# A change to a kernel

A Trainium2 kernel in Tile. Each change is traced through the code before it is run; then its result is given, and at the end why.

## The inputs

From the reference program:

~~~python
D_MODEL = 1024
BATCH = 1
SEQ = 1024
DEPTH = 1
D_MIX = D_MODEL
D_MLSTM = D_MIX // 2
D_SSM = D_MIX - D_MLSTM
MLSTM_HEADS = 4
MLSTM_DV = D_MLSTM // MLSTM_HEADS
MLSTM_DQK = MLSTM_DV // 2
MLSTM_CHUNK = 128
QK_CONV = 5
SSM_GROUP = 16
SSM_GROUPS = D_SSM // SSM_GROUP
SSM_STATE = 64
D_FF = 2816
N_SUB = 3
DEEP_ALPHA = (2.0 * DEPTH) ** 0.25
DEEP_BETA = (8.0 * DEPTH) ** -0.25
LN_EPS = 1e-5
F_BIAS_LO = 3.0
F_BIAS_HI = 6.0
LOG_STEP_MIN = math.log(1e-3)
LOG_STEP_MAX = math.log(1e-1)
Q_COLS = MLSTM_HEADS * MLSTM_DQK
K_COLS = MLSTM_HEADS * MLSTM_DQK
V_COLS = D_MLSTM
O_COLS = D_MLSTM
IG_COLS = 2 * MLSTM_HEADS
FG_COLS = 2 * MLSTM_HEADS
U_COLS = D_SSM
SPLIT_POINTS = (Q_COLS, Q_COLS + K_COLS, Q_COLS + K_COLS + V_COLS,
                Q_COLS + K_COLS + V_COLS + O_COLS,
                Q_COLS + K_COLS + V_COLS + O_COLS + IG_COLS,
                Q_COLS + K_COLS + V_COLS + O_COLS + IG_COLS + FG_COLS)
_first_inputs = setup_inputs
~~~

The reference program's inputs, by name, type and shape:

~~~text
x: float32 [1, 1024, 1024]
c: float32 [1, 1024]
w_ada: float32 [1, 1024, 9216]
b_ada: float32 [1, 9216]
ffn1_w_up: float32 [1, 1024, 5632]
ffn1_w_down: float32 [1, 2816, 1024]
ln1_g: float32 [1, 1024]
ln1_b: float32 [1, 1024]
w_in: float32 [1, 1024, 2064]
b_in: float32 [1, 2064]
qk_conv_w: float32 [1, 5, 512]
qk_conv_b: float32 [1, 512]
mlstm_norm_g: float32 [1, 512]
ssm_lam_re: float32 [1, 2, 32, 64]
ssm_lam_im: float32 [1, 2, 32, 64]
ssm_log_step: float32 [1, 2, 32]
ssm_b_re: float32 [1, 32, 64, 16]
ssm_b_im: float32 [1, 32, 64, 16]
ssm_c_re: float32 [1, 2, 32, 16, 64]
ssm_c_im: float32 [1, 2, 32, 16, 64]
ssm_d: float32 [1, 512]
ssm_glu_w: float32 [1, 512, 512]
ssm_glu_b: float32 [1, 512]
ssm_norm_g: float32 [1, 512]
w_out: float32 [1, 1024, 1024]
ln2_g: float32 [1, 1024]
ln2_b: float32 [1, 1024]
ffn2_w_up: float32 [1, 1024, 5632]
ffn2_w_down: float32 [1, 2816, 1024]
ln3_g: float32 [1, 1024]
ln3_b: float32 [1, 1024]
~~~

## The kernel

This version passes the check below. Parts that the changes do not touch are left out, as marked.

~~~python
import math
from contextlib import ExitStack
import concourse.bass as bass
import concourse.tile as tile
from concourse import mybir
F32 = mybir.dt.float32
F32R = mybir.dt.float32r
I32 = mybir.dt.int32
AF = mybir.ActivationFunctionType
OP = mybir.AluOpType
AX = mybir.AxisListType
PSUM = bass.MemoryType.PSUM
DRAM = bass.MemoryType.DRAM
D = 1024
S = 1024
# ... lines 16 to 31 left out
def mm3(nc, out, ah, al, bh, bl, first, last, more=False):
# ... lines 33 to 188 left out
class Stream:
# ... lines 190 to 194 left out
    def add(self, src, n, uses=1):
# ... lines 196 to 207 left out
        K, V = self.K, self.K.nc.any
# ... lines 209 to 230 left out
    def add_left(self, a11, a12, a21, a22, p, kept, hold):
        src = {"a11": a11, "a12": a12, "a21": a21, "a22": a22}
        names = {5: ("a21", "a22"), 6: ("a11",), 3: ("a12",), 1: (), 7: ("a21",), 2: ("a12",), 4: ("a22",)}[p]
        load = () if hold and p in (7, 2, 4) else names
        def fn(c):
            V, r = self.K.nc.any, dict(zip(load, self.raws.pop(c)))
# ... lines 237 to 259 left out
        self.chunks.append((tuple(src[n] for n in load), 512, fn))
# ... lines 261 to 270 left out
    def load(self, lim):
        while self.nl <= min(lim, len(self.chunks) - 1):
            srcs, n, _ = self.chunks[self.nl]
            if self.nl > self.ns and self.K.slots + len(srcs) > NSLOT - 1:
                break
            rs = []
            for src in srcs:
                r = self.K.S()
                self.K.nc.sync.dma_start(r[:, :n], src)
                rs.append(r)
            self.raws[self.nl] = rs
            self.nl += 1
    def ensure(self, c):
        while self.ns <= min(c + AHEAD_SPLIT, len(self.chunks) - 1):
            if self.ns > c and self.K.slots + SPARE > NSLOT:
                break
            self.load(self.ns)
            self.chunks[self.ns][2](self.ns)
            self.ns += 1
        self.load(c + AHEAD_SPLIT + AHEAD_LOAD)
# ... lines 291 to 309 left out
class Kern:
    def __init__(self, ctx, tc, I, O, phases=("ffn1", "mixer", "ffn2")):
        self.tc, self.nc, self.I, self.O, self.phases = tc, Clock(self, tc.nc), I, O, phases
        self.slots, self.tight, self.empty = 0, False, [0.0] * NSLOT
        ctx.enter_context(tc.manual_schedule())
        per = ctx.enter_context(tc.tile_pool(name="per", bufs=1))
        self.sb = ctx.enter_context(tc.tile_pool(name="sb", bufs=1))
        self.ps = ctx.enter_context(tc.tile_pool(name="ps", bufs=1, space=PSUM))
        dr = ctx.enter_context(tc.tile_pool(name="dram", bufs=1, space=DRAM))
# ... lines 319 to 323 left out
        self.R = [[None, None] for _ in range(KD)]
        self.Mh = [[None, None] for _ in range(KD)]
        self.Ml = [[None, None] for _ in range(KD)]
        self.ident = per.tile([128, 128], F32, name="ident")
        self.meanw = per.tile([128, 128], F32, name="meanw")
        self.one = per.tile([128, 1], F32, name="one")
        self.vec = per.tile([128, sum(w for _, w in VECS)], F32, name="vec")
# ... lines 331 to 343 left out
        self.Wd = dr.tile([8, 2, 128, 512], F32, name="Wd")
# ... lines 345 to 355 left out
    def S(self, shape=(128, 512), dt=F32):
        t = self.sb.tile(list(shape), dt, name="s", tag="s", bufs=NSLOT)
        return Ref(t, Slot(self, t.tensor.name))
# ... lines 359 to 363 left out
    def bank(self, hold=False):
# ... lines 365 to 416 left out
    def refill(self, lane):
        nc = self.nc
        for _ in range(8):
# ... lines 420 to 462 left out
    def settle(self, lane):
        for b in [b for b, hold in lane.banks.items() if not hold and b in self.live]:
            if not any(b in op.r or b in op.w for op in lane.q if not callable(op)):
                self.give(b)
                del lane.banks[b]
# ... lines 468 to 483 left out
    def run_jobs(self):
        jobs, st = self.jobs, self.st
        np_ = 0
        for i, j in enumerate(jobs):
# ... lines 488 to 496 left out
            for _ in j.run():
                self.pump()
    def consts(self):
        nc, I = self.nc, self.I
# ... lines 501 to 514 left out
    def ada(self, js):
        nc = self.nc
        todo = [(j, y) for j in js for y in range(2)]
        def load(j, y):
            return [self.ada_load(j, 4 * y + x) for x in range(4)]
        nxt = load(*todo[0])
# ... lines 521 to 529 left out
        for i, (j, y) in enumerate(todo):
            w, nxt = nxt, load(*todo[i + 1]) if i + 1 < len(todo) else None
            yield
            pb = self.bank()
            for x in range(4):
                for kc in range(KD):
                    c = slice(kc % 4 * 32, kc % 4 * 32 + 32)
                    nc.tensor.matmul(pb[c, x * 128:x * 128 + 128], self.cpad[:, kc, :], w[x][kc // 4][:, kc % 4, :],
                                     start=x == 0 and kc < 4, stop=x == 3 and kc >= 4)
            del w
# ... lines 540 to 547 left out
            del acc
# ... lines 549 to 557 left out
        V = self.nc.vector
        s1 = self.Gp[sub]
        V.tensor_scalar(s1, self.mod(sub, 1), 1.0, None, op0=OP.add)
        V.tensor_tensor(self.Bp[sub], s1, self.v[b], op=OP.mult)
        V.tensor_tensor(self.Bp[sub], self.Bp[sub], self.mod(sub, 0), op=OP.add)
        V.tensor_tensor(s1, s1, self.v[g], op=OP.mult)
# ... lines 564 to 568 left out
    def rsqrt(self, y, v, t):
        V = self.nc.vector
        V.tensor_scalar(y.bitcast(I32), v.bitcast(I32), -0.5, 1597463007.0, op0=OP.mult, op1=OP.add)
        for _ in range(3):
# ... lines 573 to 575 left out
    def ln(self, h, g, b, sub, flag):
        nc = self.nc
        V, A, n = nc.vector, nc.any, HT
# ... lines 579 to 591 left out
        V.tensor_tensor(s0, s0, s1, op=OP.add)
        nc.tensor.matmul(pm, self.meanw, s0, start=True, stop=True)
        del s0, s1
# ... lines 595 to 612 left out
        del q, x, sq
# ... lines 614 to 621 left out
        for k in range(KD):
# ... lines 623 to 626 left out
            del m
# ... lines 628 to 638 left out
    def up_jobs(self, w_up, f0, n, sub, skip=0, afirst=0, drains=((), ()), halves=(0, 1)):
# ... lines 640 to 646 left out
        def job(i, u, h, cs):
            def run():
                pt = self.bank()
                ws = [st.get(c) for c in cs]
                for k in range(KD):
                    wh, wl = ws[k // 4]
                    c = slice((k % 4) * 128, (k % 4 + 1) * 128)
# ... lines 654 to 682 left out
    def hidden(self, sub, f, h, x):
        nc, V = self.nc, self.nc.any
# ... lines 685 to 698 left out
        t1, t2, t4 = (self.S() for _ in range(3))
        V.tensor_tensor(t1, b12, b11, op=OP.subtract)
        put(5, t1)
        V.tensor_tensor(t2, b22, t1, op=OP.subtract)
        put(6, t2)
        V.tensor_tensor(b12, b22, b12, op=OP.subtract)
        put(7, b12)
        V.tensor_tensor(t4, b21, t2, op=OP.subtract)
        put(4, t4)
    def tokens_mix(self, sub):
        nc = self.nc
        V = nc.any
        yield from self.wait(("m", sub, 0), ("m", sub, 1))
        T = self.T = [[None] * 4 for _ in range(4)]
# ... lines 713 to 726 left out
    def pair_jobs(self, w_up, f, sub):
        nc, st = self.nc, self.st
        V = nc.vector
# ... lines 730 to 733 left out
        bank = {}
# ... lines 735 to 767 left out
        def job(p):
            def run():
# ... lines 770 to 776 left out
                for k in range(4):
                    c = slice(k * 128, (k + 1) * 128)
                    rh, rl = right(p, k)
                    mm3(nc, b, wh[:, c], wl[:, c], rh, rl, p in opens and k == 0, k == 3, p not in opens)
                    if f == NF - 1:
                        del rh, rl
# ... lines 783 to 792 left out
    def down_jobs(self, w, rows, x, sub, passes, drain=(), after=None, fetch=None):
# ... lines 794 to 807 left out
        for pi, units in enumerate(passes):
            banks = {}
            new, last = halves([units]) - halves(passes[:pi]), halves([units]) - halves(passes[pi + 1:])
            ys = sorted({k // 4 for k, _ in units})
            for i, kt in enumerate(rows):
# ... lines 813 to 817 left out
                def run(i=i, units=units, banks=banks, ys=ys, last=last, pi=pi):
# ... lines 819 to 825 left out
                    for un in units:
                        k, hh = un
                        wh, wl = ws[k // 4]
                        cc = slice(k % 4 * 128, k % 4 * 128 + 128)
                        mm3(nc, banks[un], wh[:, cc], wl[:, cc], *hsp[i, hh], i == 0, i == n - 1)
                        yield
                    for hh in last:
                        del hsp[i, hh]
# ... lines 834 to 868 left out
    def drop_m(self):
        self.Mh, self.Ml = ([[None, None] for _ in range(KD)] for _ in range(2))
# ... lines 871 to 878 left out
    def product_jobs(self, w, n, sub, src, post):
        nc, st = self.nc, self.st
        V = nc.vector
        kept = [{} for _ in range(n)]
# ... lines 883 to 906 left out
        def job(p, i, wc, tc, banks):
            def run():
                if i == 0:
                    self.room(4)
                    banks.extend(self.bank() for _ in range(4))
# ... lines 912 to 917 left out
                for m in range(4):
                    cc = slice(m * 128, m * 128 + 128)
# ... lines 920 to 939 left out
    def add_to(self, sub, k, h, x, cs=slice(0, HT)):
# ... lines 941 to 960 left out
    def end_jobs(self, w, rows, sub):
        nc, st = self.nc, self.st
        hc, wc = {}, {}
        def load(i, h):
            hc[i, h] = st.add(self.Hd[i][:, h * HT:(h + 1) * HT], 512, 4)
            if h == 0:
                for y in range(2):
                    wc[i, y] = st.add_gated(w[i * 128:(i + 1) * 128, 512 * y:512 * y + 512], y, S // 128)
            return len(st.chunks) - 1
        for t in range(S // 128):
            h, ts = self.tok(t)
            if t % 4 == 0:
                last = {i: load(i, h) for i in rows}
            banks = []
            for i in rows:
                def run(t=t, h=h, ts=ts, i=i, banks=banks):
                    if i == rows[0]:
                        n = 2 if t == S // 128 - 1 else 4
                        self.room(n)
                        banks.extend(self.bank() for _ in range(n))
# ... lines 981 to 995 left out
    def end_ln(self, t, banks):
        nc = self.nc
        V = nc.vector
# ... lines 999 to 1001 left out
        xs = [self.S() for _ in range(2)]
# ... lines 1003 to 1030 left out
    def start_jobs(self):
# ... lines 1032 to 1034 left out
        def job(k):
            def run():
# ... lines 1037 to 1043 left out
                del self.x0[k, 0], self.x0[k, 1]
# ... lines 1045 to 1054 left out
    def start_loads(self):
        nc, I = self.nc, self.I
        for k in range(KD):
            self.ld[1, k] = self.ada_load(1, k)
            self.mark(("ld", 1, k))
            x = self.xs[k] = [self.S() for _ in range(2)]
# ... lines 1061 to 1065 left out
            del x, r
# ... lines 1067 to 1071 left out
    def start_mods(self):
        nc = self.nc
        V = nc.vector
# ... lines 1075 to 1077 left out
        todo = [(1, [k]) for k in range(KD)] + [(0, list(range(KD))[slice(*x)]) for x in START_G]
        for j, ks in todo:
# ... lines 1080 to 1082 left out
            if n == 1:
# ... lines 1084 to 1095 left out
                del x
            else:
                pa = self.bank()
                for x, k in enumerate(ks):
                    w = self.ld.pop((j, k))
                    for kc in range(KD):
                        c = slice(kc % 4 * 32, kc % 4 * 32 + 32)
# ... lines 1103 to 1114 left out
            del w, acc
# ... lines 1116 to 1125 left out
    def start_w(self):
        nc = self.nc
        for k in range(KD):
# ... lines 1129 to 1133 left out
            del r, wh, wl
            self.mark(("w", k))
            yield
    def start_m(self):
        nc = self.nc
        pb = None
        for h in range(2):
            for k in range(KD):
                yield from self.wait(("g", 0, k), ("s", k))
                if h == 0:
# ... lines 1144 to 1147 left out
                    del r
# ... lines 1149 to 1158 left out
                del x
# ... lines 1160 to 1170 left out
    def s5_gen(self):
        nc, I = self.nc, self.I
        V, P = nc.vector, nc.gpsimd
        G = 32
        pk = [self.S([128, 16, G]) for _ in range(2)]
# ... lines 1176 to 1180 left out
        def load_bc(q):
            bc = self.S([128, 4, 8, 16])
            gs = slice(q * 8, (q + 1) * 8)
            for d in range(2):
                for c, n in enumerate(("b_re", "b_im")):
                    nc.sync.dma_start(bc[d * 64:(d + 1) * 64, c], I[n][:, gs])
            for c, n in enumerate(("c_re", "c_im")):
                nc.sync.dma_start(bc[:, 2 + c], I[n][:, gs])
# ... lines 1189 to 1211 left out
        V.tensor_tensor(lrs, lr, step, op=OP.mult)
        exp(mag, lrs)
        yield
        V.tensor_tensor(a0, li, step, op=OP.mult)
# ... lines 1216 to 1219 left out
        r2, b0, b1 = t(), t(), t()
        bi = t().bitcast(I32)
        V.tensor_scalar(bi, a1.bitcast(I32), 1, None, op0=OP.bitwise_and)
        V.tensor_copy(b0, bi)
        V.tensor_scalar(bi, a1.bitcast(I32), 2, None, op0=OP.bitwise_and)
        V.tensor_copy(b1, bi)
        V.tensor_scalar(b1, b1, -1.0, 1.0, op0=OP.mult, op1=OP.add)
        yield
        V.tensor_tensor(r2, a0, a0, op=OP.mult)
        V.tensor_scalar(a2, r2, 1.0 / 362880.0, -1.0 / 5040.0, op0=OP.mult, op1=OP.add)
        for c in (1.0 / 120.0, -1.0 / 6.0):
            V.tensor_tensor(a2, a2, r2, op=OP.mult)
            V.tensor_scalar(a2, a2, c, None, op0=OP.add)
        V.tensor_tensor(a2, a2, r2, op=OP.mult)
        V.tensor_tensor(a2, a2, a0, op=OP.mult)
        V.tensor_tensor(a2, a2, a0, op=OP.add)
        V.tensor_scalar(a3, r2, -1.0 / 3628800.0, 1.0 / 40320.0, op0=OP.mult, op1=OP.add)
        for c in (-1.0 / 720.0, 1.0 / 24.0, -0.5, 1.0):
            V.tensor_tensor(a3, a3, r2, op=OP.mult)
            V.tensor_scalar(a3, a3, c, None, op0=OP.add)
        yield
        V.tensor_tensor(a1, a3, a2, op=OP.subtract)
        V.tensor_tensor(a1, a1, b0, op=OP.mult)
        V.tensor_tensor(sn, a2, a1, op=OP.add)
        V.tensor_tensor(sn, sn, b1, op=OP.mult)
        V.tensor_tensor(cs, a3, a1, op=OP.subtract)
        V.tensor_scalar(b0, b0, -2.0, 1.0, op0=OP.mult, op1=OP.add)
        V.tensor_tensor(b1, b1, b0, op=OP.mult)
        V.tensor_tensor(cs, cs, b1, op=OP.mult)
        yield
        abr, abi, cfr, cfi = t(), t(), t(), t()
        V.tensor_tensor(abr, mag, cs, op=OP.mult)
        V.tensor_tensor(abi, mag, sn, op=OP.mult)
        V.tensor_scalar(a0, abr, -1.0, None, op0=OP.add)
        V.tensor_tensor(a1, lr, lr, op=OP.mult)
        V.tensor_tensor(a2, li, li, op=OP.mult)
        V.tensor_tensor(a1, a1, a2, op=OP.add)
        V.reciprocal(a3, a1)
        V.tensor_tensor(a1, a0, lr, op=OP.mult)
        V.tensor_tensor(a2, abi, li, op=OP.mult)
        V.tensor_tensor(a1, a1, a2, op=OP.add)
        V.tensor_tensor(cfr, a1, a3, op=OP.mult)
        V.tensor_tensor(a1, abi, lr, op=OP.mult)
        V.tensor_tensor(a2, a0, li, op=OP.mult)
        V.tensor_tensor(a1, a1, a2, op=OP.subtract)
        V.tensor_tensor(cfi, a1, a3, op=OP.mult)
        yield
        def cmul(orr, oi, xr, xi, yr, yi, p, q):
            V.tensor_tensor(p, xr, yr, op=OP.mult)
            V.tensor_tensor(q, xi, yi, op=OP.mult)
            V.tensor_tensor(orr, p, q, op=OP.subtract)
            V.tensor_tensor(p, xr, yi, op=OP.mult)
            V.tensor_tensor(q, xi, yr, op=OP.mult)
            V.tensor_tensor(oi, p, q, op=OP.add)
        u = self.S([128, 7, 2, G])
        ur, ui = u[:, 0, 0], u[:, 0, 1]
        b2, b3 = t(), t()
        def renorm(xr, xi):
            V.tensor_tensor(a0, xr, xr, op=OP.mult)
            V.tensor_tensor(a1, xi, xi, op=OP.mult)
            V.tensor_tensor(a0, a0, a1, op=OP.add)
            V.tensor_scalar(a0, a0, -0.5, 1.5, op0=OP.mult, op1=OP.add)
            V.tensor_tensor(xr, xr, a0, op=OP.mult)
            V.tensor_tensor(xi, xi, a0, op=OP.mult)
        renorm(cs, sn)
        cmul(b2, b3, cs, sn, cs, sn, a0, a1)
        renorm(b2, b3)
        yield
        cmul(cs, sn, b2, b3, b2, b3, a0, a1)
        renorm(cs, sn)
        cmul(ur, ui, cs, sn, cs, sn, a0, a1)
        renorm(ur, ui)
        yield
        V.tensor_tensor(a0, mag, mag, op=OP.mult)
        V.tensor_tensor(a0, a0, a0, op=OP.mult)
        V.tensor_tensor(self.r8, a0, a0, op=OP.mult)
        cfur, cfui = t(), t()
        V.tensor_tensor(a0, cfr, ur, op=OP.mult)
        V.tensor_tensor(a1, cfi, ui, op=OP.mult)
        V.tensor_tensor(cfur, a0, a1, op=OP.add)
# ... lines 1300 to 1306 stand in the diff
            renorm(u[:, i, 0], u[:, i, 1])
            yield
        pn = [self.S([128, 10, G]) for _ in range(2)]
        V.memset(pn[0][:, 0], 1.0)
        V.memset(pn[1][:, 0], 0.0)
        V.tensor_copy(pn[0][:, 1], abr)
        V.tensor_copy(pn[1][:, 1], abi)
        for j in range(2, 10):
            x, y = j // 2, j - j // 2
            cmul(pn[0][:, j], pn[1][:, j], pn[0][:, x], pn[1][:, x], pn[0][:, y], pn[1][:, y], a0, a1)
            if j % 2:
                yield
        pw = [self.S([128, G, 10]) for _ in range(2)]
        pv_ = self.S([128, 2, G, 8])
        pv = [pv_[:, c] for c in range(2)]
        for c in range(2):
            V.tensor_copy(pw[c][0:64], pn[c][0:64].rearrange("p j g -> p g j"))
            V.tensor_copy(pw[c][64:128], pn[c][64:128, 9::-1].rearrange("p j g -> p g j"))
            V.tensor_copy(pv[c][0:64], pn[c][0:64, 0:8].rearrange("p j g -> p g j"))
            V.tensor_copy(pv[c][64:128], pn[c][64:128, 7::-1].rearrange("p j g -> p g j"))
            yield
        del pn
        if S5_LATE:
            yield from self.wait(("down", 0))
        for q in range(4):
            bc = bcn if q else load_bc(0)
            if q < 3:
                bcn = load_bc(q + 1)
            qs = slice(q * 8, (q + 1) * 8)
            br, bi_, cr, ci = (bc[:, i] for i in range(4))
            cz = self.S([128, 2, 8, 32])
            cz = [cz[:, c] for c in range(2)]
            cb = [x.rearrange("p (a b) (c h) -> p a b c h", b=2, c=2) for x in cz]
            cv = self.S([128, 4, 8, 16])
            t1, t2, cv = cv[:, 2], cv[:, 3], [cv[:, c] for c in range(2)]
            for x in cb:
                P.memset(x[:, :, 0, 1], 0.0)
                P.memset(x[:, :, 1, 0], 0.0)
            for out, fr, fi in ((cv, cfur, cfui), (None, cfr, cfi)):
                fr = fr[:, qs].unsqueeze(2).to_broadcast([128, 8, 16])
                fi = fi[:, qs].unsqueeze(2).to_broadcast([128, 8, 16])
                if out:
                    cmul(*out, br, bi_, fr, fi, t1, t2)
                else:
                    for o, x, y, op in ((0, fr, fi, OP.subtract), (1, fi, fr, OP.add)):
                        V.tensor_tensor(t1, br, x, op=OP.mult)
                        V.tensor_tensor(t2, bi_, y, op=OP.mult)
                        p1, p2 = (t.rearrange("p (a b) h -> p a b h", b=2) for t in (t1, t2))
                        for e in range(2):
                            V.tensor_tensor(cb[o][:, :, e, e], p1[:, :, e], p2[:, :, e], op=op)
                yield
            pks = [self.bank(True), self.bank(True)]
            for b4 in range(2):
                b = 2 * q + b4
                ws = []
                for b2_ in range(2):
                    bt = 2 * b + b2_
                    gs = slice(2 * bt, 2 * bt + 2)
                    ls_ = slice(4 * b4 + 2 * b2_, 4 * b4 + 2 * b2_ + 2)
                    w = [self.S([128, 2, 10, 16]) for _ in range(2)]
                    t1, t2 = self.S([128, 2, 10, 16]), self.S([128, 2, 10, 16])
                    def bcs(x):
                        return x[:, ls_].unsqueeze(2).to_broadcast([128, 2, 10, 16])
                    def bcj(x):
                        return x[:, gs].unsqueeze(3).to_broadcast([128, 2, 10, 16])
                    P.tensor_tensor(t2, bcs(ci), bcj(pw[1]), op=OP.mult)
                    V.tensor_tensor(t1, bcs(cr), bcj(pw[0]), op=OP.mult)
                    yield
                    V.tensor_tensor(w[0], t1, t2, op=OP.subtract)
                    P.tensor_tensor(t2, bcs(ci), bcj(pw[0]), op=OP.mult)
                    yield
                    V.tensor_tensor(t1, bcs(cr), bcj(pw[1]), op=OP.mult)
                    yield
                    V.scalar_tensor_tensor(w[1], t1, -1.0, t2, op0=OP.mult, op1=OP.subtract)
                    yield
                    for c in range(2):
                        nc.sync.dma_start(
                            self.Wd[b, c, :, b2_ * 256:(b2_ + 1) * 256].rearrange("p (g x) -> p g x", g=2),
                            w[c][:, :, 1:9, :].rearrange("p g j h -> p g (j h)"))
                    ws.append(w)
                    del t1, t2, w
                    yield
                for c in range(2):
                    for gi in range(2):
                        for b2_ in range(2):
                            co = slice(32 * (2 * b4 + b2_), 32 * (2 * b4 + b2_) + 32)
                            for d in range(2):
                                l = slice(d * 64, d * 64 + 64)
# ... lines 1395 to 1398 left out
                del ws
                yield
                gs = slice(4 * b, 4 * b + 4)
                ls_ = slice(4 * b4, 4 * b4 + 4)
                def vb(x):
                    return x[:, ls_].unsqueeze(2).to_broadcast([128, 4, 8, 16])
                def vj(x):
                    return x[:, gs].unsqueeze(3).to_broadcast([128, 4, 8, 16])
                for c in range(2):
                    t1, t2 = self.S([128, 4, 8, 16]), self.S([128, 4, 8, 16])
                    P.tensor_tensor(t2, vb(cv[1]), vj(pv[1 - c]), op=OP.mult)
# ... lines 1410 to 1421 left out
                    del t1, t2, vt
# ... lines 1423 to 1436 left out
        eb = [self.S([128, G, 16]) for _ in range(2)]
# ... lines 1438 to 1448 left out
        for b in range(8):
            gs = slice(4 * b, 4 * b + 4)
            def A(c):
                return ea[:, c, gs].unsqueeze(3).to_broadcast([128, 4, 8, 16])
            def B(c):
                return eb[c][:, gs].unsqueeze(2).to_broadcast([128, 4, 8, 16])
            for c in range(2):
                t1, t2 = self.S([128, 4, 8, 16]), self.S([128, 4, 8, 16])
                P.tensor_tensor(t2, A(1), B(1 - c), op=OP.mult)
# ... lines 1458 to 1463 left out
                del t1, t2
    def bc_ap(self, t, off, ap):
        return bass.AP(tensor=t.tensor, offset=t.offset + off, ap=ap)
    def in_jobs(self, drains):
        nc, I, st = self.nc, self.I, self.st
        V, P = nc.vector, nc.gpsimd
# ... lines 1470 to 1475 left out
        def f_out(i, h, pt):
# ... lines 1477 to 1491 left out
            else:
                if h == 0:
                    x = cur[i] = [self.S([128, 516]) for _ in range(2)]
                    P.memset(x[0][:, 0:2], 0.0)
                    P.memset(x[1][:, 514:516], 0.0)
# ... lines 1497 to 1503 left out
        def f_job(i, h, cs):
            def run():
                pt = self.bank()
                ws = [st.get(c) for c in cs]
                for k in range(KD):
                    wh, wl = ws[k // 4]
                    c = slice((k % 4) * 128, (k % 4 + 1) * 128)
# ... lines 1511 to 1517 left out
        def t_job(wi, h, k, c, banks):
            def run():
                if k == 0:
# ... lines 1521 to 1524 left out
                    banks.extend(self.bank() for _ in range(4))
                wh, wl = st.get(c)
                for t in range(4):
                    ts = slice(t * 128, (t + 1) * 128)
                    mm3(nc, banks[t], self.Mh[k][h][:, ts], self.Ml[k][h][:, ts], wh, wl, k == 0, k == KD - 1)
                if k == KD - 1:
                    for t in range(4):
                        if wi == 0:
                            x = self.S([128, 4, 129])
                            P.memset(x[:, :, 128:129], 1.0)
# ... lines 1535 to 1541 left out
                    if h:
                        del bvo[wi]
# ... lines 1544 to 1554 left out
        for n, (what, h) in enumerate(IN_ORDER):
# ... lines 1556 to 1568 left out
            if h not in [x for _, x in IN_ORDER[n + 1:]]:
                self.jobs.append(Job(-1, drop(h)))
    def conv(self, x, i):
        V = self.nc.vector
# ... lines 1573 to 1586 left out
    def gates(self):
        nc = self.nc
        V = nc.vector
        NR = 36
        RW = (slice(0, 4), slice(32, 36))
# ... lines 1592 to 1595 left out
        es = [self.S()[64:100] for _ in range(2)]
# ... lines 1597 to 1607 left out
        del es, gf, f, x
        yield
        gb = [self.S([NR, 512]) for _ in range(2)]
        gm = [self.S([NR, 512]) for _ in range(2)]
# ... lines 1612 to 1617 left out
        def sl(d, c):
            lo = (c % 4) * 128
            return slice(lo, lo + 128) if d == 0 else slice(lo + 127, lo - 1 if lo else None, -1)
# ... lines 1621 to 1626 left out
        del lf
        for h in range(2):
            for r in RW:
                V.tensor_tensor(gi[h][r], gi[h][r], gb[h][r], op=OP.subtract)
        yield
        for j in range(8):
            for d in range(2):
                r = RW[d]
                c = j if d == 0 else 7 - j
                h, s = c // 4, sl(d, c)
                le = (c % 4) * 128 + (127 if d == 0 else 0)
                V.tensor_tensor_scan(gm[h][r, s], gi[h][r, s], gi[h][r, s], mm[r, c:c + 1], op0=OP.max, op1=OP.max)
                V.tensor_copy(me[r, c:c + 1], gm[h][r, le:le + 1])
                cn = c + 1 if d == 0 else c - 1
                if 0 <= cn < 8:
                    V.tensor_tensor(mm[r, cn:cn + 1], gb[h][r, le:le + 1], me[r, c:c + 1], op=OP.add)
            yield
        for d in range(2):
            for h in range(2):
                nc.sync.dma_start(self.Mr[d, :, h * 512:(h + 1) * 512], gm[h][RW[d]])
        V.tensor_tensor(dc, mm, me, op=OP.subtract)
        nc.scalar.activation(dc, dc, AF.Exp)
        for d in range(2):
            nc.sync.dma_start(self.Dc[d], dc[RW[d]])
        for hh in range(2):
            nc.sync.dma_start(self.dec[hh * 64:(hh + 1) * 64].rearrange("p d a c -> p (d a) c"),
                              self.bc_ap(self.Dc, hh * 8, [[0, 64], [16, 4], [1, 8]]))
        yield
        def ch(x):
            return x.rearrange("p (c t) -> p c t", c=4)
        def cols_of(x, q, h):
            pb = self.bank()
            for c in range(4):
                nc.tensor.transpose(pb[:, c * NR:(c + 1) * NR], x[:, c * 128:(c + 1) * 128], self.ident[:NR, :NR])
            pv = pb[:, :4 * NR].rearrange("p (c r) -> p c r", c=4)
            for d in range(2):
                nc.scalar.activation(self.gcols[:, 4 * h:4 * h + 4, q, d, :], pv[:, :, 32 * d:32 * d + 4], AF.Copy)
        for h in range(2):
            cs = slice(4 * h, 4 * h + 4)
            cols_of(gi[h], 0, h)
            x = self.S([NR, 512])
            V.memset(x, 0.0)
            for r in RW:
                V.tensor_tensor(ch(x)[r], mm[r, cs].unsqueeze(2).to_broadcast([4, 4, 128]), ch(gm[h])[r],
                                op=OP.subtract)
            yield
            nc.scalar.activation(x, x, AF.Exp)
            for d in range(2):
                nc.sync.dma_start(self.Wr[d, :, h * 512:(h + 1) * 512], x[RW[d]])
            del x
            for r in RW:
                V.tensor_tensor(gb[h][r], gb[h][r], gm[h][r], op=OP.add)
                V.tensor_tensor(ch(gi[h])[r], ch(gi[h])[r], me[r, cs].unsqueeze(2).to_broadcast([4, 4, 128]),
                                op=OP.subtract)
            yield
            y = self.S([NR, 512])
            V.memset(y, 0.0)
            for r in RW:
                nc.scalar.activation(y[r], gb[h][r], AF.Exp, scale=-1.0)
            yield
            cols_of(y, 2, h)
            del y
            nc.scalar.activation(gi[h], gi[h], AF.Exp)
            yield
            cols_of(gi[h], 3, h)
            yield
    def s5_mix(self, par):
        nc = self.nc
        V, P, A = nc.vector, nc.gpsimd, nc.any
        def gx(x):
            return x.rearrange("p (g c) -> p g c", g=4)
        def load(src):
            t = self.S()
            nc.sync.dma_start(t, src)
            return t
        def loads(b):
            ct, g4 = b // 2, 4 * (b % 2)
            u = self.S([128, 4, 128])
            nc.sync.dma_start(u, self.Ud[ct].rearrange("j h g c -> (j h) g c")[:, g4:g4 + 4, :])
            v = [load(self.Vd[b, c]) for c in range(2)]
            e = [load(self.Ed[b, c]) for c in range(2)]
            return u, v, e
        def loads2(b):
            ct, g4 = b // 2, 4 * (b % 2)
            w = [load(self.Wd[b, c]) for c in range(2)]
            mt = self.S([128, 4, 128])
            nc.sync.dma_start(mt, self.Md[ct].rearrange("j h g x -> (j h) g x")[:, g4:g4 + 4, :])
            return w, mt
        def zmm(u, v):
# ... lines 1716 to 1723 stand in the diff
        yield
        u, v, e = nxt
        z = zmm(u, v)
        v = nxt = None
        for b in range(par, 8, 2):
# ... lines 1729 to 1736 stand in the diff
            V.tensor_tensor(t[1], ei, z[1], op=OP.mult)
            yield
            A.tensor_tensor(t[0], t[0], t[1], op=OP.add)
            V.tensor_tensor(t[2], er, z[1], op=OP.mult)
            V.tensor_tensor(t[3], ei, z[0], op=OP.mult)
            self.free(*z)
            yield
            A.tensor_tensor(t[2], t[2], t[3], op=OP.subtract)
            yield
            zs = t[2], t[0]
            del t
            s = []
# ... lines 1749 to 1759 stand in the diff
            del zs, zc, x, rt, rf, s
            t = [self.S() for _ in range(4)]
            if b < 6:
                yield from self.wait(("u", b // 2 + 1))
                nxt = loads(b + 2)
            A.tensor_tensor(t[0], ei, si, op=OP.mult)
            A.tensor_tensor(t[1], er, sr, op=OP.mult)
            yield
            A.tensor_tensor(t[0], t[1], t[0], op=OP.subtract)
            A.tensor_tensor(t[2], er, si, op=OP.mult)
            A.tensor_tensor(t[3], ei, sr, op=OP.mult)
            yield
            A.tensor_tensor(t[2], t[2], t[3], op=OP.add)
            del si, sr, e, er, ei
# ... lines 1774 to 1783 stand in the diff
            nc.sync.dma_start(self.Yd[ct].rearrange("t h g c -> (t h) g c")[:, g4:g4 + 4, :], y)
            self.mark(("y", b))
            del t, w, mt, y
            if b < 6:
                u, v, e = nxt
                z = zmm(u, v)
            v = nxt = None
            yield
    def glu(self):
        nc, I = self.nc, self.I
        V, P = nc.vector, nc.gpsimd
        gbn = self.v["glu_bn"]
        gbh = self.small("gbh", [128, 4], 1)
        V.tensor_scalar(gbh, gbn[:, :4], 0.5, None, op0=OP.mult)
        y = {}
        for k in range(4):
            yield from self.wait(("y", 2 * k), ("y", 2 * k + 1))
            for h in range(2):
                t = y[k, h] = self.S()
                nc.sync.dma_start(t.rearrange("p (t c) -> p t c", t=4),
                                  self.Yd[k, 4 * h:4 * h + 4].rearrange("t h g c -> (h g) t c"))
            yield
        gw = []
        for k in range(4):
            gw.append(self.S())
            nc.sync.dma_start(gw[k], I["glu_w"][:, k])
        for k in range(4):
            for h in range(2):
                nc.scalar.activation(y[k, h], y[k, h], AF.Gelu_apprx_tanh)
        for k in range(4):
            self.mixed[4 + k] = [self.S() for _ in range(2)]
        yield
        for k in range(4):
            gw[k] = self.st.split(gw[k])
            yield
        for h in range(2):
            y2, acc, ys = [], None, []
            for k in range(4):
                ys.append(self.st.split(y[k, h]))
            yield
            for co in range(4):
                pb = self.bank()
                cc = slice(co * 128, (co + 1) * 128)
                for k in range(4):
                    mm3(nc, pb, gw[k][0][:, cc], gw[k][1][:, cc], *ys[k], k == 0, k == 3)
                if co == 3:
                    del ys
                    if h:
                        del gw
                t = self.S()
                nc.scalar.activation(t, pb, AF.Tanh, scale=0.5, bias=gbh[:, co:co + 1])
                V.scalar_tensor_tensor(t, t, 1.0, y[co, h], op0=OP.add, op1=OP.mult)
                y2.append(t)
                sq = self.S()
                nc.scalar.activation(sq, t, AF.Square)
                if co == 0:
                    acc = sq
                else:
                    nc.any.tensor_tensor(acc, acc, sq, op=OP.add)
                del t, sq
                yield
            pv = self.bank()
            for t in range(4):
                self.colsum(pv[:, t:t + 1], acc[:, t * 128:(t + 1) * 128], self.meanw[:, :1])
            del acc
            for k in range(4):
                del y[k, h]
            v = self.small("gv", [128, 3, 4])
            V.tensor_scalar(v[:, 0], pv[:, :4], D / 512.0, 4.0 * EPS, op0=OP.mult, op1=OP.add)
            self.rsqrt(v[:, 1], v[:, 0], v[:, 2])
            yield
            pr = self.bank(True)
            for t in range(4):
                nc.tensor.transpose(pr[:, t * 128:(t + 1) * 128], v[:, 1, t:t + 1].to_broadcast([128, 128]), self.ident)
            prv = pr.rearrange("p (t c) -> p t c", t=4)
            for co in range(4):
                for x in range(2):
                    o = self.mixed[4 + co][x].rearrange("p (c t) -> p t c", t=8)[:, 4 * h:4 * h + 4, :]
                    cc = slice(64 * x, 64 * x + 64)
                    V.scalar_tensor_tensor(o, y2[co].rearrange("p (t c) -> p t c", t=4)[:, :, cc],
                                           gbn[:, 4 + co:5 + co], prv[:, :, cc], op0=OP.mult, op1=OP.mult)
                yield
            self.free(pr)
    def tok(self, c):
        return c // 4, slice((c % 4) * 128, (c % 4 + 1) * 128)
    def mlstm(self):
        nc = self.nc
        V, P = nc.vector, nc.gpsimd
# ... lines 1872 to 1876 left out
        for d in range(2):
            P.affine_select(mk[:, d], mk[:, d], pattern=[[1, 128]] if d == 0 else [[-1, 128]], compare_op=OP.is_ge,
                            fill=1e30, base=0, channel_multiplier=-1 if d == 0 else 1)
        self.PT, self.KT, self.cell, self.first, self.over = {}, {}, {}, set(), 0
        for h in range(4):
            self.mixed[h] = [self.S() for _ in range(2)]
# ... lines 1883 to 1893 left out
        for j, cs in enumerate(pairs):
# ... lines 1895 to 1900 left out
            for x, c in enumerate(cs):
                hc, ts = self.tok(c)
                mrs = ms[x]
                for d in range(2):
                    P.tensor_tensor(mrs[d], mrs[d], mk[:, d].unsqueeze(1).to_broadcast([128, 4, 128]), op=OP.add)
# ... lines 1906 to 1910 left out
                for a in range(2):
                    for p in range(2):
                        l = slice(p * 64, p * 64 + 64)
# ... lines 1914 to 1924 left out
                del mrs
                ms[x] = None
                yield
            del kt
    def direction(self, d):
        nc = self.nc
        V, P = nc.vector, nc.gpsimd
# ... lines 1932 to 1934 left out
        for j in range(8):
            c = j if d == 0 else 7 - j
            hc, ts = self.tok(c)
            if j in (1, 4):
# ... lines 1939 to 1943 left out
                del x
# ... lines 1945 to 1953 left out
            for a in range(2):
                for p in range(2):
                    if j:
                        l = slice(p * 64, p * 64 + 64)
# ... lines 1958 to 1992 left out
            del v, KT, PT
            if second:
                del self.v1[c], self.KT[c]
# ... lines 1996 to 2002 left out
        V = nc.vector
# ... lines 2004 to 2008 left out
        V.scalar_tensor_tensor(x, o, 1.0, x, op0=OP.add, op1=OP.mult)
# ... lines 2010 to 2031 left out
        nc, I = self.nc, self.I
# ... lines 2033 to 2043 left out
        nc, I = self.nc, self.I
# ... lines 2045 to 2079 left out
def pack(inp):
# ... lines 2081 to 2124 left out
    a["vecs"] = np.concatenate([vec[n] for n, _ in VECS], 1)
# ... lines 2126 to 2135 left out
    I = {k[3:]: nc.dram_tensor(k, list(v.shape), mybir.dt.from_np(v.dtype), kind="ExternalInput").ap()
         for k, v in arrays.items()}
# ... lines 2138 to 2142 left out
~~~

## The check

Each version is built for the chip and then run in the instruction-level simulator with its race detector on. The run must end, and the outputs must be finite and agree with the reference within bounds. A version can fail by a data race, a semaphore race, a deadlock, NaN or inf, wrong values, a read of memory that it has not written, or a refusal by the build. The simulator fills memory that was never written with NaN and refuses most reads of bytes that still belong to an earlier tile. Tile gives a tile its slot at its first write; tiles of one tag take their slots in the order in which the code first writes them, while other ready work may be reordered; a deadlock over slots is found when the kernel is built.

## Change 1, to the kernel above

~~~diff
--- before.py
+++ after.py
@@ -1300,7 +1300,6 @@
         V.tensor_tensor(a0, cfi, ur, op=OP.mult)
         V.tensor_tensor(a1, cfr, ui, op=OP.mult)
         V.tensor_tensor(cfui, a0, a1, op=OP.subtract)
-        V.tensor_scalar(ui[64:128], ui[64:128], -1.0, None, op0=OP.mult)
         yield
         for i in range(1, 7):
             cmul(u[:, i, 0], u[:, i, 1], u[:, i - 1, 0], u[:, i - 1, 1], u[:, i - 1, 0], u[:, i - 1, 1], a0, a1)
@@ -1716,8 +1715,10 @@
             z = [self.bank(True), self.bank(True)]
             for g in range(4):
                 for c in range(2):
-                    nc.tensor.matmul(z[c][:, g * 128:(g + 1) * 128], v[c][:, g * 128:(g + 1) * 128], u[:, g, :],
-                                     start=True, stop=True)
+                    for d in range(2):
+                        l = g * 128 + 64 * d
+                        nc.tensor.matmul(z[c][64 * d:64 * d + 64, g * 128:(g + 1) * 128], v[c][:, l:l + 64],
+                                         u[:, g, ::-1] if d else u[:, g, :], start=True, stop=True)
             return z
         yield from self.wait(("u", 0), ("tables",))
         nxt = loads(par)
@@ -1729,8 +1730,7 @@
             er, ei = e
             rt = self.S([128, 4, 128])
             nc.scalar.activation(rt, self.r8[:, 4 * b:4 * b + 4].unsqueeze(2).to_broadcast([128, 4, 128]), AF.Copy)
-            P.memset(rt[0:64, :, 0:1], 0.0)
-            P.memset(rt[64:128, :, 127:128], 0.0)
+            P.memset(rt[:, :, 0:1], 0.0)
             rf = rt.rearrange("p g c -> p (g c)")
             t = [self.S() for _ in range(4)]
             V.tensor_tensor(t[0], er, z[0], op=OP.mult)
@@ -1749,11 +1749,8 @@
             w, mt = loads2(b)
             for zc in zs:
                 x = self.S([128, 514])
-                V.tensor_tensor_scan(x[0:64, 2:514], rf[0:64], zc[0:64], 0.0, op0=OP.mult, op1=OP.add)
-                V.tensor_tensor_scan(x[64:128, 511::-1], rf[64:128, ::-1], zc[64:128, ::-1],
-                                     0.0, op0=OP.mult, op1=OP.add)
-                P.memset(x[0:64, 1:386:128], 0.0)
-                P.memset(x[64:128, 128:513:128], 0.0)
+                V.tensor_tensor_scan(x[:, 2:514], rf, zc, 0.0, op0=OP.mult, op1=OP.add)
+                P.memset(x[:, 1:386:128], 0.0)
                 s.append(x[:, 1:513])
                 yield
             si, sr = s
@@ -1774,10 +1771,15 @@
             yield
             yb = self.bank()
             for g in range(4):
-                gs = slice(g * 128, (g + 1) * 128)
-                nc.tensor.matmul(yb[:, gs], mt[:, g, :], u[:, g, :], start=True, stop=False)
-                nc.tensor.matmul(yb[:, gs], w[0][:, gs], t[0][:, gs], start=False, stop=False)
-                nc.tensor.matmul(yb[:, gs], w[1][:, gs], t[2][:, gs], start=False, stop=True)
+                nc.tensor.matmul(yb[:, g * 128:(g + 1) * 128], mt[:, g, :], u[:, g, :], start=g == 0, stop=False)
+            for c in range(2):
+                for d in range(2):
+                    l = slice(64 * d, 64 * d + 64)
+                    for g in range(4):
+                        gs = slice(g * 128, (g + 1) * 128)
+                        x = gx(t[2 * c])[l, g]
+                        nc.tensor.matmul(yb[:, gs], w[c][l, gs], x[:, ::-1] if d else x, start=False, stop=c + d == 2)
+            del x
             y = self.S([128, 4, 128])
             nc.scalar.activation(y, gx(yb), AF.Copy)
             ct, g4 = b // 2, 4 * (b % 2)
~~~

### Trace

**Step 1. The hunks.**
- Hunk 1 (`s5_gen`): drops the negation of `ui[64:128]`; touches `u[:, 0, 1]`, hence the powers `u[:, 1..6]`.
- Hunk 2 (`zmm`): each matmul into the held banks `z[0]`, `z[1]` becomes two, outputs on partitions 0-63 and 64-127, `u` reversed for d = 1.
- Hunk 3: two memsets of `rt` become `rt[:, :, 0:1]` on 128 partitions.
- Hunk 4: one scan over 128 partitions into `x[:, 2:514]`, one memset `x[:, 1:386:128]`.
- Hunk 5: the `yb` bank: four `mt` matmuls with `start=g == 0`, then 16 matmuls with 64-row operands `w[c][l, gs]`, `gx(t[2 * c])[l, g]`; `del x`.

**Step 2. Hunk 2, addresses and flags.** For g = 0, c = 0: d = 0 has l = 0, stationary `v[0][:, 0:64]`, output `z[0][0:64, 0:128]`; d = 1 has l = 64, output `z[0][64:128, 0:128]`. For g = 3, d = 1: l = 448, columns 448:512 of `v[c]`, output columns 384:512. All lie inside [128, 512]. Does a later `start=True` harm an earlier output? It clears bits, not data, and every matmul has `start=True, stop=True`, so each overwrites. The 16 outputs cover both banks wholly before `V.tensor_tensor(t[0], er, z[0], ...)` reads. Contraction is 128 rows for all, so these differ by column tile only; the Trainium skill, page "PSUM — Partial Sum Buffer", allows different column tiles into one bank on disjoint partitions. Output starts 0 and 64 are legal tile positions. No collision here.

**Step 3. The reversed moving operand.** `u[:, g, ::-1]` starts at element 127 of group g and steps -1 within the partition, 128 elements, in bounds; `u` is written whole by the DMA in `loads`. Whether the build accepts a negative step on a matmul's moving operand the Trainium skill does not say. This stays a possible refusal, not a shown one. Effect: on partitions 64-127, column j of `z` now holds chunk 127 - j.

**Step 4. Hunks 3 and 4, the scan.** Old rows 64-127 scanned backwards, resetting at column 127 of each group. With columns reversed per group, a forward scan needs the reset at column 0, which `P.memset(rt[:, :, 0:1], 0.0)` gives after the ScalarE copy fills `rt`. Other columns hold `r8`, constant along a group. The scan writes `x[:, 2 + i]` for i = 0..511; `s` is `x[:, 1:513]`, so s[k] = scan[k - 1]. The memset hits x columns 1, 129, 257, 385, which are s[0], s[128], s[256], s[384]. Column 1 is the only read column the scan does not write, and the memset writes it. Column 0 is never read. Both scan inputs start at partition 0. The GpSimd memsets target SBUF; the second overlaps the scan's bytes, an order Tile tracks. No unwritten read results.

**Step 5. Hunk 1, the phase sign.** `cfur`, `cfui` are formed before the removed line and do not change. Let θ be the angle of `(ur, ui)`. The lines that build `Ed` from `u` are partly left out; the check below takes E[c] = exp(iθc) per row, with θ negated on rows 64-127 in the old code. The code forms z·conj(E) (`t[0]` real, `t[2]` imaginary), scans with `r8`, then multiplies by E. Forward rows: the result at k is the sum over c < k of r^(k-1-c) exp(iθ(k-c)) z[c]. Old backward rows, with E = exp(-iθc): sum over c > k of r^(c-k-1) exp(iθ(c-k)) z[c]. New backward rows in j = 127 - c with E = exp(iθj): sum over j' < j of r^(j-1-j') exp(iθ(j-j')) z[j'], and j - j' = c' - k. The two agree, so dropping the negation matches the reversal. The removed line is a VectorE operation whose next reader, `cmul`, now depends on `renorm(ur, ui)`; no wait is lost.

**Step 6. Hunk 5, accumulation bits.** g = 0 has `start=True`: 128 output partitions, so the bits of the whole bank clear on all four quadrants, and columns 0:128 are written. g = 1, 2, 3 have `start=False` on clear bits and overwrite columns 128:512. All bits are then set, so by the bits alone the 16 later matmuls add. `stop` is true only for c = 1, d = 1, the last write of each column group. `x[:, ::-1]` for d = 1 restores chunk order; `w[0]` pairs with `t[0]`, `w[1]` with `t[2]`, as before. In value, two 64-row sums equal the old 128-row sum. `x` was deleted earlier, is rebound in the loop, and `del x` releases the view on `t[2]`, so the slot count is as before.

**Step 7. Hunk 5, row tiles.** `l = slice(64 * d, 64 * d + 64)` slices both operands. For d = 0, `w[c][0:64, gs]` and `gx(t[2 * c])[0:64, g]` sit on array rows 0-63; for d = 1 on rows 64-127. The row tile follows the operands' start partition. The output in both cases is `yb[:, gs]`: all 128 partitions of one bank. Issue order for b = par:
- c = 0, d = 0: g = 0..3, row tile 0, columns 0:128 … 384:512
- c = 0, d = 1: g = 0..3, row tile 64, the same columns
- c = 1, d = 0, then c = 1, d = 1 likewise.

At three boundaries (d 0→1, 1→0, 0→1) adjacent matmuls come from different row tiles and write the same bank and the same quadrants.

**Step 8. Does anything order them?** The Trainium skill, page "TensorE: Matmul & The Clock Gate", states that matmuls start and end in program order, and also that matmuls on distinct row groups run concurrently, starting about 4 ns apart. So (c = 0, d = 1, g = 0) may start while (c = 0, d = 0, g = 3) still streams. Their columns differ (0:128 against 384:512), but the Trainium skill, page "PSUM — Partial Sum Buffer", says different row tiles must not access one bank at once, that software must synchronise them, and that such writes into one bank × quadrant raise the collision error. Tile gives two TensorE instructions queue order only. At the first boundary both matmuls read `w[0]` and `t[2 * 0]`, already waited for by the d = 0 group, so the d = 1 group needs no new wait. No `yield`, no other engine's access and no second bank stands between them. The printed lines leave two row tiles writing `yb` unordered, on every trip b = par, …, par + 6. The old code had one 128-row tile throughout, so the conflict is new. The body of `self.bank` and the `Clock` wrapper are left out.

**Step 9. Space.** No tile or bank is added; `zmm` still holds two banks and `yb` one.

**Step 10. Weighing.** The arithmetic, the resets and the written ranges hold (steps 2, 4, 5, 6). A refusal of the reversed matmul operand would come first, at the build, but no printed line or rule shows it. The row-tile conflict in `yb` follows from the printed loop on the first trip of `s5_mix` and does not depend on the schedule of other engines. The forecast is a failure by a PSUM bank conflict between the d = 0 and d = 1 matmuls into `yb`.

Verdict before the run: it fails with a data race (chance of passing: 30 in 100).

### Result

The version failed with a data race.

~~~text
PsumBankConflict: PSUM bank conflict (core 0): PE WRITE(b_10056) and the earlier PE WRITE(b_10056) both use PSUM bank 6, partitions 0-31, and nothing orders them: the earlier instruction is PE instruction #4886 and engine PE is only synchronized with PE instructions through #4866. PSUM collision: two Tensor Engine matmuls from different row tiles (stationary operands at SBUF partitions 0 and 64, tiling mode 64x128) write the same PSUM bank quadrant (partitions 0-127 and 0-127) without ordering. The PE array runs different row tiles of one tiling mode concurrently; on trn2 this is NRT error 1004 (PSUM_COLLISION) at 4 or more fp32 columns per matmul and silently wrong sums at 1-2 columns.
Prior Instruction I-10262 :  PE Matmult out=[dt.float32@b_10056_set+384:[[512, 128], [1, 128]]] in=[dt.float32@s_10036_set+384:[[512, 64], [1, 128]], dt.float32@s_9992_set+384:[[512, 64], [1, 128]]] start_tensor_calc=False stop_tensor_calc=False tile_size=(64, 128) tile_position=(0, 0) 
Current Instruction I-10263 :  PE Matmult out=[dt.float32@b_10056_set:[[512, 128], [1, 128]]] in=[dt.float32@s_10036_set+32895:[[512, 64], [-1, 128]], dt.float32@s_9992_set+32768:[[512, 64], [1, 128]]] start_tensor_calc=False stop_tensor_calc=False tile_size=(64, 128) tile_position=(64, 0) 
~~~

## Trying a fix

Steps 7 and 8 found this: I-10262 is c = 0, d = 0, g = 3 on row tile (0, 0), I-10263 is d = 1, g = 0 on (64, 0), both into `b_10056`. The repair must restore chunk order in SBUF, so one 128-row tile writes `yb`.

~~~diff
--- before.py
+++ after.py
@@ -1763,22 +1763,21 @@
             A.tensor_tensor(t[1], er, sr, op=OP.mult)
             yield
-            A.tensor_tensor(t[0], t[1], t[0], op=OP.subtract)
-            A.tensor_tensor(t[2], er, si, op=OP.mult)
-            A.tensor_tensor(t[3], ei, sr, op=OP.mult)
-            yield
-            A.tensor_tensor(t[2], t[2], t[3], op=OP.add)
+            def join(o, p, q, op):
+                o, p, q = gx(o), gx(p), gx(q)
+                V.tensor_tensor(o[0:64], p[0:64], q[0:64], op=op)
+                V.tensor_tensor(o[64:128, :, ::-1], p[64:128], q[64:128], op=op)
+            join(t[2], t[1], t[0], OP.subtract)
+            A.tensor_tensor(t[0], er, si, op=OP.mult)
+            A.tensor_tensor(t[1], ei, sr, op=OP.mult)
+            yield
+            join(t[3], t[0], t[1], OP.add)
             del si, sr, e, er, ei
             yield
             yb = self.bank()
             for g in range(4):
-                nc.tensor.matmul(yb[:, g * 128:(g + 1) * 128], mt[:, g, :], u[:, g, :], start=g == 0, stop=False)
-            for c in range(2):
-                for d in range(2):
-                    l = slice(64 * d, 64 * d + 64)
-                    for g in range(4):
-                        gs = slice(g * 128, (g + 1) * 128)
-                        x = gx(t[2 * c])[l, g]
-                        nc.tensor.matmul(yb[:, gs], w[c][l, gs], x[:, ::-1] if d else x, start=False, stop=c + d == 2)
-            del x
+                gs = slice(g * 128, (g + 1) * 128)
+                nc.tensor.matmul(yb[:, gs], mt[:, g, :], u[:, g, :], start=True, stop=False)
+                nc.tensor.matmul(yb[:, gs], w[0][:, gs], t[2][:, gs], start=False, stop=False)
+                nc.tensor.matmul(yb[:, gs], w[1][:, gs], t[3][:, gs], start=False, stop=True)
             y = self.S([128, 4, 128])
             nc.scalar.activation(y, gx(yb), AF.Copy)
~~~

Every matmul into `yb` now contracts 128 rows, so no two row tiles meet there. The reversed joins write `t[2]` and `t[3]`, never their own inputs, and the four tiles keep their first-write order, with no extra slot or bank. Each block gains two VectorE instructions. The remaining risks are values resting on the left-out `Ed` lines, and the column-tiled `zmm`, whose outputs occupy disjoint quadrants. A pass is likely. Chance of passing: 84 in 100.

The patched version passed the check.

The run confirms that the row-tile conflict in `yb` is gone and that the values agree; the patched version was not run on a chip. The patch cures the fault and gives up hunk 5's 64-row matmuls. "must restore chunk order in SBUF" is false: a PSUM tile per row tile, with the two summed afterwards, would end the conflict too (not run). "gains two VectorE instructions" is not shown: four `V` calls replace two `A` calls, which is two instructions more, but `A` is `nc.any` and the printed lines do not fix the engine of the replaced calls. No run tested the joins alone.

## Why change 1 failed

The rule comes from the Trainium skill, page "PSUM — Partial Sum Buffer": different row tiles must not access one bank at once, and software must order them. The page reports error 1004 from 4 fp32 columns up and these writes have 128, so a chip would be harmed too (not run). The earlier kernel was protected by 128-row operands.

The trace in hindsight. Steps 7 and 8 decided it and hold; step 8 named the very pair reported.

The doubt of step 3 is settled for the build: the reported matmul carries the -1 step, and the patched version keeps `u[:, g, ::-1]`; on a chip, not run. Step 5 rested on a guessed form of `Ed`, whose lines are partly left out; the patched version keeps that change and agrees with the reference in the simulator. Step 8 rested on the left-out `self.bank` and `Clock`; the message shows they added no ordering between that pair. The first trip, named in step 10, is not confirmed by the message.

To carry over. When a change splits a matmul's 128-row contraction into partition slices of its operands, check whether matmuls from different row tiles write the same PSUM bank and quadrant with only queue order between them; disjoint columns do not make that safe.
